# A change to a kernel

A Trainium2 kernel in raw Bass. Each change is traced through the code before it is run; then its result is given, and at the end why.

## The inputs

From the reference program:

~~~python
D_MODEL = 1024
BATCH = 1
SEQ = 256
DEPTH = 1
HEAD_DIM = 64
ROT_DIM = HEAD_DIM // 4
ROPE_THETA = 500000.0
NORM_EPS = 1e-6
NEG_INF = -1e30
BIG = 1e30
A_HEADS = 8
A_BLOCK = 256
A_TOPK = 3
A_QBLOCK = 64
B_HEADS = 8
B_KV_HEADS = 2
B_GROUP = B_HEADS // B_KV_HEADS
CMP_LEN = 32
CMP_STRIDE = 16
CMP_HIDDEN = 256
SLC_BLOCK = 64
SLC_TOPN = 16
WINDOW = 512
B_QBLOCK = 64
PEER_HEADS = 8
PEER_NKEYS = 128
PEER_N = PEER_NKEYS * PEER_NKEYS
PEER_QDIM = 256
PEER_HALF = PEER_QDIM // 2
PEER_TOPK = 16
PEER_CHUNK = 128
A_WIDTH = A_HEADS * HEAD_DIM
B_WIDTH = B_HEADS * HEAD_DIM
B_KV_WIDTH = B_KV_HEADS * HEAD_DIM
N_BRANCH = 2
IN_COLS = 3 * A_WIDTH + B_WIDTH + 6 * B_KV_WIDTH + 3 * B_HEADS + N_BRANCH * D_MODEL
DEPTH_2 = 2
N_MIXERS = 2
N_ATTN_LAYERS = (DEPTH_2 + 1) // 2
N_POOL_LAYERS = DEPTH_2 // 2
GRID_W = 64
EPS = 1e-6
N_HEADS = D_MODEL // HEAD_DIM
N_KV_HEADS = 4
GQA_GROUP = N_HEADS // N_KV_HEADS
Q_BLOCK = 128
ROPE_THETA_2 = 10000.0
ROPE_PAIRS = HEAD_DIM // 4
def setup_inputs(seed=0):
    out = dict(first_inputs(seed))
    for name, value in second_inputs(seed + 1).items():
        if name != "x":
            out[name + "_2"] = value
    return out
def setup_inputs(seed=0):
    import zlib
    import numpy as np
    out = dict(_drawn_inputs(seed))
    spreads = {}
    factors = {'b_merge': 2.994,
     'a_q_g': 4.592,
     'a_k_g': 3.921,
     'b_q_g': 3.898,
     'b_kc_g': 6.066,
     'b_ks_g': 5.519,
     'b_kw_g': 5.397,
     'cmp_pos_k': 4.72,
     'cmp_k_b1': 8.0,
     'cmp_k_b2': 8.0,
     'cmp_v_b1': 5.614,
     'cmp_v_b2': 3.386,
     'attn_norm_2': 4.946,
     'attn_q_gain_2': 8.0,
     'attn_k_gain_2': 7.574,
     'xattn_norm_2': 7.773,
     'mem_norm_2': 5.405,
     'ffn_conv_b_2': 3.004}
    for name, (base, spread) in spreads.items():
        noise = np.random.default_rng([zlib.crc32(name.encode()), seed]).standard_normal(out[name].shape)
        drawn = base * np.exp(spread * noise) if base else spread * noise
        out[name] = __import__('jax').numpy.asarray(drawn.astype(out[name].dtype))
    for name, factor in factors.items():
        out[name] = (out[name] * factor).astype(out[name].dtype)
    return out
~~~

## The kernel

This version passes the check below. Parts that the changes do not touch are left out, as marked.

~~~python
from contextlib import ExitStack
import numpy as np
import concourse.bass as bass
from concourse import mybir
F32 = mybir.dt.float32
F32R = mybir.dt.float32r
U32 = mybir.dt.uint32
BF16 = mybir.dt.bfloat16
ALU = mybir.AluOpType
ACT = mybir.ActivationFunctionType
AXX = mybir.AxisListType.X
P = 128
S = 256
T = S // P
D = 1024
KD = D // P
HD = 64
# ... lines 18 to 29 left out
PEER_HEADS, NKEYS, TOPK = 8, 128, 16
# ... lines 31 to 37 left out
GRID_W = 64
UNIT_COLS = 1024
ROT = 16
RAW = 8
NSPLIT = 4
# ... lines 43 to 64 left out
UNIT = {name: n for n, name in enumerate(UNITS)}
CHOICE = UNIT[("xk", 0, 0)]
# ... lines 67 to 69 left out
FIRST2 = UNIT[("xk", 1, 0)]
PRELOAD = 96
# ... lines 72 to 81 stand in the diff
GATES_BEHIND = {("scores", 0): (0, 3), ("scores", 1): (3, 4), ("turns", 1): (4, 5), ("scores", 3): (5, 6), ("turns", 3): (6, 7),
# ... lines 83 to 86 left out
def bank_groups():
# ... lines 88 to 100 left out
    out += [(("pq", g), "a") for g in range(3)]
# ... lines 102 to 107 stand in the diff
    for i in range(DEPTH2):
# ... lines 109 to 119 left out
GROUPS = bank_groups()
GROUP = {name: q for q, (name, _) in enumerate(GROUPS)}
RING = 4
def freed(q):
    who = GROUPS[q][1]
    return who, sum(1 for _, w in GROUPS[:q + 1] if w == who)
FILLED = {"attn": 0, "ffn0": 1, "x1": 3}
NORMS = ["norm1", "mem", "norm2", "attn", "x0", "ffn0", "pool", "x1", "ffn1", "final"]
TURNS = ["norm1", "mem0", "norm2", "mem1", "attn", "x0", "ffn0", "x1", "ffn1"]
GAINS_OF = TURNS + ["pool"]
BY_FACTORS = ("norm1", "norm2", "ffn1")
FIRST_TURN = {0: (0, 0), 1: (1, 0), 2: (2, 0), 6: (2, 1), 3: (3, 0), 7: (3, 1), 4: (6, 0), 5: (7, 0)}
FIRST_SIGNALS = {0: 1, 1: 2, 2: 3, 6: 3, 3: 4, 7: 4, 4: 5, 5: 6}
IN_HALVES = 2
SPREAD = ("norm2", "ffn1")
# ... lines 135 to 139 left out
    def __init__(self, at=0):
        self.at = at
# ... lines 142 to 145 left out
IDENT, EPSC, GAINS, IOTA = SM.take(P), SM.take(1), SM.take(len(GAINS_OF) * KD), SM.take(NKEYS)
# ... lines 147 to 154 left out
def block_stack(nc: bass.Bass, x, mem, weights, expert_u, expert_v, small, layer1, band, wide_gains, out):
    with ExitStack() as ctx:
        def sb(name, shape, dt=F32):
            return ctx.enter_context(nc.sbuf_tensor(name, shape, dt))
        def sem(name):
            return ctx.enter_context(nc.semaphore(name))
# ... lines 161 to 163 left out
        HT_room = sb("HT", [P, 2 * KD * S + 128], F32R)
        wsplit = sb("wsplit", [P, NSPLIT, 2, UNIT_COLS], F32R)
        root_table = stat[:, 10:11]
# ... lines 167 to 172 stand in the diff
            at = HT_BEGINS.get(name, 0)
            return HT_room[:, at:at + 2 * KD * S].rearrange("p (b k s) -> p b k s", b=2, k=KD)
        HT = HT_at("norm1")
        ident = smalls[:, IDENT]
        iota = smalls[:, IOTA]
# ... lines 178 to 183 left out
        def tensor(scope, name, *dims, dt=F32):
            return scope.enter_context(nc.sbuf_tensor(name, [P, *dims], dt))
        def area(t, cols, *dims, dt=None):
            v = t[:, cols.take(int(np.prod(dims)))]
            if dt is not None:
                v = v.bitcast(dt)
            names = " ".join(f"d{i}" for i in range(len(dims)))
            sizes = {f"d{i}": d for i, d in enumerate(dims)}
            return v.rearrange(f"p ({names}) -> p {names}", **sizes) if len(dims) > 1 else v
        def f32(ap):
            return ap.bitcast(F32)
# ... lines 195 to 217 left out
        c.at = 20 * S
        rtmp1 = area(attn1, c, 2, T, 8, ROT)
        c.at = 20 * S
# ... lines 221 to 225 left out
        c.at = 20 * S + 2048
# ... lines 227 to 259 left out
        pick = tensor(choice, "pick", 16 * S + T * PEER_HEADS * 2 * NKEYS + 6500)
# ... lines 261 to 263 left out
        srep = area(pick, c, 2, NKEYS)
# ... lines 265 to 268 left out
        tv = area(pick, c, T, PEER_HEADS, TOPK)
        ti = area(pick, c, T, PEER_HEADS, TOPK, dt=U32)
        tab = area(pick, c, 2, T * PEER_HEADS * TOPK, dt=U32)
        ptab = area(pick, c, 4 * T * PEER_HEADS * TOPK // 2, dt=BF16).rearrange("p (a t k h) -> p a t k h", a=4, t=T, k=TOPK)
        at16 = area(pick, c, T * PEER_HEADS * TOPK, dt=BF16).rearrange("p (s n) -> p s n", s=2)
# ... lines 274 to 295 stand in the diff
        H2 = tensor(second, "H2", T, D)
        inner = ExitStack()
# ... lines 298 to 333 left out
            return head_block(n, NORMED, projq, sq1, hstat1)
# ... lines 335 to 342 stand in the diff
                return raw0[:, slot, :] if slot < 4 else raw1a[:, slot - 4, :]
            return raw1b[:, slot, :] if slot < 4 else raw0[:, slot - 4, :]
# ... lines 345 to 347 left out
        w_landed = [sem(f"w_landed{s}") for s in range(RAW)]
        w_hi, w_freed = sem("w_hi_made"), sem("w_freed")
        w_lo_up0 = sem("w_lo_of_first_up_by_pool")
        w_lo_key1 = sem("w_lo_of_second_key_by_pool")
        w_lo_out, w_lo_cmp = sem("w_lo_out_by_vector"), sem("w_lo_odd_of_compression_by_vector")
# ... lines 353 to 365 stand in the diff
        bank_full = sem("bank_full")
        bank_freed = {"a": sem("bank_freed_by_scalar"), "d": sem("bank_freed_by_vector")}
        norm_half = sem("norm_half")
        warm_made, first_turned = sem("warm_tile_made"), sem("first_turned")
        half_hi, half_lo = sem("first_half_of_unit_hi"), sem("first_half_of_unit_lo")
        norm_sq, norm_root, norm_h, norm_t = sem("norm_sq"), sem("norm_root"), sem("norm_h"), sem("norm_t")
        norm_a, norm_d = sem("norm_hi_by_scalar"), sem("norm_lo_by_vector")
# ... lines 373 to 381 left out
        last_gate_full, cmp_value = sem("last_gate_full"), sem("cmp_value")
# ... lines 383 to 388 stand in the diff
        a_w, a_v = sem("a_weighted"), sem("a_times_v")
# ... lines 390 to 395 left out
        def bank(name):
            return PS[4 + GROUP[name] % RING]
        def wait_full(eng, name):
            eng.wait_ge(bank_full, sum(1 for n, _ in GROUPS[:GROUP[name] + 1] if n[0] not in ("ya", "yb", "y2", "pt2", "yx", "xvb", "held", "mt") and n != ("mg", 7)))
        def wait_freed(eng, name):
            who, count = freed(GROUP[name])
            if who == "x":
                eng.wait_ge(xvb_out[name[1]], 1)
            elif who == "n":
                eng.wait_ge(norm_d, KD * TURNS.index("mem0") + 2 * (name[1] + 1))
            elif who == "m":
                eng.wait_ge(last_gate_made, 4)
            elif who == "t":
                eng.wait_ge(t_out, JOBS["self"] + 2 * (name[1] + 1))
            else:
                eng.wait_ge(bank_freed[who], count)
# ... lines 412 to 415 left out
        def lo_made(u):
# ... lines 417 to 433 left out
            return w_lo_even, u // 2 + 1 - (1 if u > UP0 else 0) - (0 if u < CHOICE else (FIRST2 - CHOICE) // 2)
        def wait_expert_slot(eng, u):
            if u - FIRST2 < 3:
# ... lines 437 to 449 stand in the diff
                "win": lambda: ("win", at[0], 3), "qkv": lambda: ("qkv", at[0], 3), "xv1": lambda: ("xv1", at[0], 3), "mg": lambda: ("mg", 2 * at[0] + 1),
# ... lines 451 to 456 left out
        def units_of_turn(name):
            first = {"norm1": ("win", 0, 0), "norm2": ("wq", 0), "attn": ("qkv", 0, 0), "x": ("xq",), "ffn": ("ffu",)}
            key = first.get(name) or first.get(name[:-1])
# ... lines 460 to 462 left out
        def turned_chunk(name, c):
            b, half = (c % 4, c // 4) if name in SPREAD else (c // 2, c % 2)
# ... lines 465 to 467 left out
        def first_chunk(c):
            b, half = FIRST_TURN[c]
# ... lines 470 to 473 left out
        def tok(t):
            return slice(t * P, (t + 1) * P)
# ... lines 476 to 552 left out
        def _(sp):
            def load(n, u):
                sp.dma_start(sb_raw(u), weights[n]).then_inc(w_landed[u % RAW], 16)
            def load_turns(n0, n1):
                with sp.Fori(n0 // RAW, n1 // RAW) as i:
                    for s in range(RAW):
                        made, count = lo_made(n0 + s - RAW)
                        sp.wait_ge(made, i * (RAW // 2) + (count - n0 // 2))
                        load(i * RAW + s, n0 + s)
            def load_units(u0, u1):
# ... lines 563 to 576 stand in the diff
                load(u, u)
            sp.dma_start(smalls[:, SMALL1:], small[:, SMALL1:]).then_inc(in_more, 16)
# ... lines 579 to 639 stand in the diff
                    sp.dma_start(X2[:, n - 4, :], park[0][:, (n - 4) * D:(n - 3) * D]).then_inc(in_x2, 16)
                elif n < 10:
# ... lines 642 to 648 stand in the diff
            for t in range(T):
                sp.wait_ge(v_parked[t], 16)
            load_units(n, n + RAW)
            sp.dma_start(kv_in[:, :, :], park[1:3].rearrange("w p d -> p w d")).then_inc(in_kv, 16)
# ... lines 653 to 655 left out
            sp.wait_ge(k_parked, 32)
# ... lines 657 to 667 left out
        def _(pe):
            state = {"frees": 0}
            def mm(out, lhsT, rhs, start, stop, **kw):
                ins = pe.matmul(out, lhsT, rhs, start=start, stop=stop, **kw)
                if state["frees"]:
                    ins.then_inc(w_freed, 1)
                    state["frees"] = 0
                return ins
# ... lines 676 to 690 left out
            def tiles_of(w, **sizes):
                return lambda part: w(part).rearrange("p (k n) -> p k n", **sizes)
            def open_bank(name):
                q = GROUP[name]
                if q >= RING:
                    wait_freed(pe, GROUPS[q - RING][0])
                return PS[4 + q % RING]
# ... lines 698 to 1133 left out
            for m in range(8):
# ... lines 1135 to 1144 left out
                elif hp < 3:
# ... lines 1146 to 1148 left out
                    ins.then_inc(bank_full, 1)
                if t == 1:
                    feature_groups(("pq",), ("wq",), queries_behind(hp), HT)
            feature_tile(open_bank(("xk", 0, 0))[:, S:2 * S], ("xk", 0, 1), memT).then_inc(bank_full, 1)
            feature_groups(("xk", 0), ("xk", 0), range(1, 4), memT)
            wide("xv0", ("xv", 0), memT, KD, lambda k: None)
            turn_by_banks(memN, lambda n: pe.wait_ge(wide_out, 4 * WIDE.index("xv0") + n + 1))
# ... lines 1156 to 1179 stand in the diff
                        ins = mm3(PS[4 + 2 * t + h][:, :], lambda a: wexp[:, s % 2, a, tok(t)],
                                  lambda b: wsplit[:, s, b, h * 512:(h + 1) * 512], start, stop, skip_group_check=True)
                        if stop:
                            ins.then_inc(wide_done, 1)
# ... lines 1184 to 1202 stand in the diff
                    open_bank(("xk", 1, g))
                b = bank(("xk", 1, g))
# ... lines 1205 to 1208 left out
                if c == 1:
                    ins.then_inc(bank_full, 1)
            pe.wait_ge(wide_out, 4 * WIDE.index("peer") + GROUP["xk", 1, 0] % RING + 1)
# ... lines 1212 to 1284 left out
        def _(pool):
            def lo_turn(i, n0, slots):
                for s in slots:
                    pool.wait_ge(w_hi, i * RAW + (s + 1))
# ... lines 1289 to 1295 stand in the diff
                for w in range(2):
# ... lines 1297 to 1303 left out
            for u in range(UP0, UP2):
                pool.wait_ge(w_hi, u + 1)
                pool.tensor_tensor(wsplit[:, u % NSPLIT, 1, :], sb_raw(u), f32(wsplit[:, u % NSPLIT, 0, :]),
# ... lines 1307 to 1330 stand in the diff
                               f32(wsplit[:, (FIRST2 + 1) % NSPLIT, 0, :]), ALU.subtract).then_inc(lo_made(FIRST2 + 1)[0], 1)
        @block.scalar
        def _(act):
            split, limit, halves = [0], [FIRST2], [0]
            def split_to(u1):
                for u in range(split[0], min(u1, limit[0])):
                    act.wait_ge(w_landed[u % RAW], 16 * (u // RAW + 1))
# ... lines 1338 to 1405 left out
            def copy_bank(name, dst, width=512, rows=P, scale=1.0):
                full(name)
                src = bank(name)[0:rows, 0:width]
                if len(dst.shape) == 3:
                    src = src.rearrange("p (a b) -> p a b", a=dst.shape[1])
                act.activation(dst, src, ACT.Copy, scale=scale).then_inc(bank_freed["a"], 1)
# ... lines 1412 to 1576 left out
            act.activation(kout[:, 1, :], bank(("xk", 0, 0))[:, S:2 * S], ACT.Copy).then_inc(bank_freed["a"], 1)
            for g in range(1, 4):
                copy_bank(("xk", 0, g), kout[:, 2 * g:2 * g + 2, :])
# ... lines 1580 to 1641 stand in the diff
            split_to(FIRST2 + 4)
# ... lines 1643 to 1645 left out
            act.dma_start(park[3][:, 0:512], kout2[:, 0:2, :].rearrange("p k s -> p (k s)")).then_inc(k_parked, 16)
# ... lines 1647 to 1724 left out
        def _(dve):
# ... lines 1726 to 1736 left out
            def link(ins):
                ins.then_inc(chain, 1)
                links[0] += 1
                dve.wait_ge(chain, links[0])
# ... lines 1741 to 1792 left out
            def copy_bank(name, dst, src):
                full(name)
                dve.tensor_copy(dst, src).then_inc(bank_freed["d"], 1)
# ... lines 1796 to 2110 left out
            def by_rank(ap):
                return ap.rearrange("p t h k -> p t k h")
# ... lines 2113 to 2134 left out
            def pick():
# ... lines 2136 to 2146 left out
                for s in range(2):
                    half = slice(s * T * P, (s + 1) * T * P)
# ... lines 2149 to 2151 left out
            def top16(values, spare, v, ix):
                link(dve.max(v[:, 0:8], values))
                dve.max_index(ix[:, 0:8], v[:, 0:8], values)
                link(dve.match_replace(spare, v[:, 0:8], values, LOW))
# ... lines 2156 to 2164 stand in the diff
                for h in range(2 * (m // 2), 2 * (m // 2) + 2):
# ... lines 2166 to 2179 left out
            dve.tensor_tensor(tv[:, :, :, :], tv[:, :, :, :], gsum[:, 0, :, :].unsqueeze(3).to_broadcast([P, T, 8, TOPK]),
                              ALU.subtract).then_inc(gate_less, 1)
            norm_out("mem1", memT)
            pick_positions()
            pick()
# ... lines 2185 to 2243 stand in the diff
            for t in range(T):
                for h in range(2):
                    wait_wide_done(dve, "peer", t, h)
                    o = X2[:, t, h * 512:(h + 1) * 512]
                    dve.tensor_tensor(o, o, PS[4 + 2 * t + h][:, :], ALU.add).then_inc(wide_out, 1)
# ... lines 2249 to 2287 left out
                            dve.tensor_tensor(o, o, bank(("py", t, g2))[:, :], ALU.add).then_inc(pool_done, 1)
# ... lines 2289 to 2350 left out
    at = np.cumsum([0, 512, 512, 512, 512, 128, 128, 128, 128, 128, 128, 24])
# ... lines 2352 to 2393 left out
    row, col = np.floor(pos / GRID_W).astype(np.float32), (pos % GRID_W).astype(np.float32)
    ang = np.stack([row[:, None] * inv, col[:, None] * inv], axis=1)
    rope2 = np.stack([np.cos(ang), np.sin(ang)]).reshape(2, T, P, 2, 16).transpose(2, 0, 1, 3, 4)
    tokens = np.arange(S)
# ... lines 2398 to 2451 left out
        args.append(nc.dram_tensor(name, v.shape, F32, kind="ExternalInput").ap())
# ... lines 2453 to 2456 left out
~~~

## The check

Each version is built for the chip and then run in the instruction-level simulator with its race detector on. The run must end, and the outputs must be finite and agree with the reference within bounds. A version can fail by a data race, a semaphore race, a deadlock, NaN or inf, wrong values, a read of memory that it has not written, or a refusal by the build. The simulator fills memory that was never written with NaN and refuses most reads of bytes that still belong to an earlier tile. The race detector takes semaphore waits and drains, with what follows from them, as order. Queue order serves between TensorE's matmuls and transposes, except in the row-tile case below; on another engine it does not order a compute instruction's write after an earlier compute instruction's read, whatever the distance. It also counts as data races, when nothing orders them, two engines on one PSUM bank and 32-partition quadrant, reads included; two matmuls from different row tiles of one tiling mode into one bank and quadrant; and two Pool instructions in which different Q7 cores both read or both write the same 16 partitions, the cores being counted from each operand's start partition. A wait on an engine's compute instruction covers its earlier compute instructions. Most reads of SBUF or PSUM bytes last written under another tensor's name are refused, padding included.

## Change 1, to the kernel above

~~~diff
--- before.py
+++ after.py
@@ -72,10 +72,10 @@
 ALONE, ALONE_END = FIRST2, len(UNITS)
 EARLY = 12
 BULK = NKEYS - EARLY
-SHIFT = 16
-ZEROED = 16
-ZERO_BEHIND = {53: 11, 64: 1, 68: 1, 72: 1, 76: 1, 80: 1}
-ROWS = NKEYS * NKEYS * S
+KEPT = 4
+TOGETHER = 4
+HOT_GROUPS = S // TOGETHER
+FIRST_HOT, HOT_SPAN = 2, 112
 QK_ORDER = (0, 4, 1, 5, 2, 3, 6)
 CMP_ROWS = B_HEADS * N_CMP
 TURNED_SLOTS = {"ab": 4, "self": 2}
@@ -102,6 +102,7 @@
     for hp in range(4):
         out += [(("sc", m), "a") for m in (2 * hp, 2 * hp + 1)] + [(("pq", g), "a") for g in queries_behind(hp)]
     out += [(("xk", 0, g), "a") for g in range(4)] + [(("ua", e), "a") for e in range(EARLY)]
+    out += [(("et", m), "aad"[m]) for m in range(3)]
     out += [(("xk", 1, 0), "a")]
     out += [(("qkv", n, t), "da"[t]) for n in range(3) for t in range(T)]
     out += [(("xv1", 0, t), "a") for t in range(T)]
@@ -167,6 +168,9 @@
         ropeg = sb("ropeg", [P, 2, 4, T, 2, 16])
         act_e = sb("act_e", [P, 2, S])
         wexp = sb("wexp", [P, 2, 2, S], F32R)
+        under_raw0 = ExitStack()
+        hot_a = under_raw0.enter_context(nc.sbuf_tensor("hot_a", [P, 2, TOGETHER, NKEYS], F32R))
+        under_raw0.close()
         raw0 = sb("raw0", [P, 4, UNIT_COLS])
         PS = [ctx.enter_context(nc.psum_tensor(f"bank{b}", [P, 512], F32)) for b in range(8)]
         def HT_at(name):
@@ -274,22 +278,38 @@
         i16b = area(pick, c, TOPK * T * PEER_HEADS, dt=BF16).rearrange("p (j s t h) -> p j s t h", j=TOPK, s=2, t=T)
         onehot16 = pq[:, :, :].rearrange("p a t -> p (a t)").bitcast(BF16).rearrange("p (j n) -> p j n", j=TOPK)
         ex = area(pick, c, 2, T, TOPK * PEER_HEADS)
+        tvk = area(pick, c, T, TOPK, PEER_HEADS)
         gsum = area(pick, c, 2, T, PEER_HEADS)
-        tokens_of = area(pick, c, T)
-        assert c.at <= pick.shape[1], (c.at, pick.shape)
         memT_flat = f32(memT[:, :, :, :]).rearrange("p a k s -> p a (k s)")
         choice.close()
         first.close()
         run = ExitStack()
-        acts = tensor(run, "acts", NKEYS, S)
+        gates = tensor(run, "gates", NKEYS, S)
         run.close()
+        eT_parts = wexp[:, :, :, :].rearrange("p a b t -> p (a b) t")
+        eT = f32(eT_parts)
+        hot_b = wsplit[:, 0, :, :].rearrange("p r (t b n) -> p r t b n", t=TOGETHER, b=2)
+        iota_bank, ones_bank = PS[2][:, 0:NKEYS], PS[3][:, :].rearrange("p (t n) -> p t n", t=TOGETHER)
+        diagonal, warm_tile = act_e[:, 0, 0:P], act_e[:, 1, 0:P]
         ropeg_flat = ropeg[:, :, :, :, :, :].rearrange("p a b c d e -> p (a b c d e)")
-        row_of, gate_of = ropeg_flat[:, 0:T * P].bitcast(U32), ropeg_flat[:, T * P:2 * T * P]
-        first_gate_rows = [f32(wexp[:, 1, n, :]) for n in range(2)]
-        gate_rows = [f32(HT_room[:, n * S:(n + 1) * S]) for n in range(4)]
-        diagonal, warm_tile, zeros = act_e[:, 0, 0:P], act_e[:, 1, 0:P], act_e[:, 1, :]
-        def block_of(n):
-            return (n + SHIFT) % NKEYS
+        a_slots = [act_e[:, 0, :], act_e[:, 1, :], ropeg_flat[:, 0:S], ropeg_flat[:, S:2 * S]]
+        a_rows = [f32(HT_room[:, n * S:(n + 1) * S]) for n in range(4)]
+        def hot_block(g):
+            return FIRST_HOT + g * HOT_SPAN // HOT_GROUPS
+        def hot_groups_at(m):
+            return [g for g in range(HOT_GROUPS) if hot_block(g) == m]
+        def hot_banks(g):
+            return [PS[4 + (2 * g + n) % 4] for n in range(2)]
+        def u_slot(n):
+            return n % 3 + 1
+        def u_raw(n):
+            return sb_raw(n) if n < RAW else raw0[:, u_slot(n), :]
+        def u_landed(n):
+            return (first_landed[n], 16) if n < RAW else (landed[u_slot(n)], 16 * ((n - RAW) // 3 + 1))
+        def v_block(e):
+            return (e + NKEYS - KEPT) % NKEYS
+        def v_landed(e):
+            return landed[e % 4], 16 * (e // 4 + 1 + sum(1 for n in range(RAW, NKEYS) if u_slot(n) == e % 4))
         second = ctx.enter_context(ExitStack())
         raw1b = tensor(second, "raw1b", 4, UNIT_COLS)
         X2 = tensor(second, "X2", T, D)
@@ -335,8 +355,7 @@
         def head_block2(n):
             return head_block(n, (N_HEADS + N_KV) * HD, qkv, sq2, hstat2)
         park = nc.dram_tensor("parked", (7, P, 2048), F32).ap()
-        gate_table = nc.dram_tensor("gate_table", (ROWS, 1), F32).ap()
-        gate_blocks = gate_table.rearrange("(i p t) o -> i p (t o)", p=P, t=S)
+        a_park = nc.dram_tensor("acts_parked", (NKEYS, P, S), F32).ap()
         def sb_raw(u):
             slot = u % RAW
             if u < FIRST2:
@@ -353,13 +372,11 @@
         w_lo_alone, ropeg_made = sem("w_lo_odd_by_vector"), sem("rope_gains_made")
         w_lo_win, ropeg1_made, qcol_made = sem("w_lo_win_by_vector"), sem("rope_gains_of_layer1"), sem("query_gains_made")
         w_lo_even, w_lo_odd, w_lo_choice = sem("w_lo_by_vector"), sem("w_lo_by_pool"), sem("w_lo_even_by_pool")
-        early_landed = [sem(f"early_landed{n}") for n in range(RAW)]
+        first_landed = [sem(f"first_u_landed{n}") for n in range(RAW)]
         landed = [sem(f"expert_landed{s}") for s in range(4)]
-        g_landed = [sem(f"gates_landed{s}") for s in range(4)]
-        e_hi = sem("expert_hi_made")
-        u_lo_first, u_lo = sem("first_u_lo_by_pool"), sem("u_lo_by_vector")
-        v_lo_even, v_lo_odd = sem("v_lo_even_by_vector"), sem("v_lo_odd_by_pool")
-        zeroed, scattered = sem("table_zeroed"), sem("gates_scattered")
+        a_landed = [sem(f"acts_landed{s}") for s in range(4)]
+        e_hi, u_lo, v_lo = sem("expert_hi_made"), sem("u_lo_by_pool"), sem("v_lo_by_vector")
+        a_parked = sem("acts_parked_again")
         x_parked, k_parked, v_parked = sem("x_parked"), sem("k_parked"), [sem(f"v_parked{t}") for t in range(T)]
         m_parked, in_memT = sem("memT_parked"), sem("in_memT")
         in_k1, in_memk, pool_scaled = sem("in_k1"), sem("in_memk"), sem("pool_scaled")
@@ -383,6 +400,8 @@
         xvb_full, xvb_out = sem("memory_values_full"), [sem("memory_values_out_by_scalar"), sem("memory_values_out_by_vector")]
         t_full, t_out, y_full = sem("probsT_full"), sem("probsT_out"), sem("y_full")
         gate_less, gate_exp, ex_done = sem("gate_less"), sem("gate_exp"), sem("experts_done")
+        et_hi, iota_made, ones_made = sem("gates_hi_by_scalar"), sem("iota_in_bank"), sem("ones_made")
+        hot_made, hot_full, hot_out = sem("hot_made"), sem("hot_full"), sem("hot_out")
         a_full, a_lo = sem("a_full"), sem("a_low_half_copied")
         a_sum, a_gelu = sem("a_halves_added"), sem("a_gelu")
         a_mul, a_hi = sem("a_times_gates"), sem("a_hi_made")
@@ -437,13 +456,6 @@
                 eng.wait_ge(a_v, NKEYS - 3 + u - FIRST2)
             else:
                 wait_wide_done(eng, "peer", T - 1, 1)
-        def u_lo_made(n):
-            return (u_lo_first, n + 1) if n < EARLY else (u_lo, n - EARLY + 1)
-        def v_lo_made(e):
-            return (v_lo_odd if e % 2 else v_lo_even), e // 2 + 1
-        def wait_first_units_used(eng):
-            for u in (CHOICE - 2, FIRST2 - 2, FIRST2 - 1):
-                eng.wait_ge(*lo_made(u))
         def units_to(name):
             kind, at = name[0], name[1:]
             last = {
@@ -563,14 +575,6 @@
                 for u in range(u0, u1):
                     sp.wait_ge(*lo_made(u - RAW))
                     load(u, u)
-                    clear(ZERO_BEHIND.get(u, 0))
-            cleared = [0]
-            def clear(n):
-                rows = ROWS // ZEROED
-                for c in range(cleared[0], cleared[0] + n):
-                    part = gate_table[c * rows:(c + 1) * rows, :].rearrange("(i p t) o -> p i (t o)", p=P, t=S)
-                    sp.dma_start(part, zeros.unsqueeze(1).to_broadcast([P, NKEYS // ZEROED, S])).then_inc(zeroed, 16)
-                cleared[0] += n
             for t in range(T):
                 sp.dma_start(X1[:, t, :], x[0, tok(t), :]).then_inc(in_x[t], 16)
             for u in range(4):
@@ -579,61 +583,63 @@
             sp.dma_start(consts1, layer1).then_inc(in_layer1, 16)
             for u in range(4, RAW):
                 load(u, u)
-            sp.wait_ge(warm_made, 1)
-            load_units(RAW, FIRST2)
+            load_units(RAW, CHOICE + RAW)
+            load_turns(CHOICE + RAW, FIRST2)
             for n in range(RAW):
                 sp.wait_ge(*lo_made(FIRST2 - RAW + n))
-                sp.dma_start(sb_raw(n), expert_u[block_of(n)]).then_inc(early_landed[n], 16)
+                sp.dma_start(sb_raw(n), expert_u[n]).then_inc(first_landed[n], 16)
             for t in range(T):
                 sp.wait_ge(wide_out, 4 * WIDE.index("xv0") + 2 * (t + 1))
                 sp.dma_start(park[2][:, t * D:(t + 1) * D], Hp[:, t, :]).then_inc(v_parked[t], 16)
             sp.wait_ge(norm_d, KD * (TURNS.index("mem1") + 1))
             sp.dma_start(park[5:7].rearrange("w p d -> p w d"), memT_flat).then_inc(m_parked, 16)
-            def load_u(n, s, b):
-                sp.dma_start(raw0[:, s, :], expert_u[b]).then_inc(landed[s], 16)
-            def load_v(e, s):
-                sp.dma_start(raw0[:, s, :], expert_v[e]).then_inc(landed[s], 16)
-            def load_gates(e, s):
-                rows = first_gate_rows[e] if isinstance(e, int) and e < 2 else gate_rows[s]
-                sp.dma_start(rows, gate_blocks[e]).then_inc(g_landed[s], 16)
-            for n in range(RAW, EARLY + 4):
-                sp.wait_ge(*u_lo_made(n - 4 if n >= RAW + 4 else n - RAW))
-                load_u(n, n % 4, block_of(n))
-            with sp.Fori(EARLY // 4 + 1, (NKEYS - SHIFT) // 4) as i:
+            def park_a(n):
+                if n < EARLY:
+                    sp.wait_ge(bank_freed["a"], freed(GROUP["ua", n])[1])
+                else:
+                    sp.wait_ge(a_gelu, n - EARLY + 1)
+                sp.dma_start(a_park[n], a_slots[n % 4]).then_inc(a_parked, 16)
+            for n in range(RAW, NKEYS):
+                sp.wait_ge(u_lo, n - 2 if n >= RAW + 3 else u_slot(n) + 1)
+                sp.dma_start(raw0[:, u_slot(n), :], expert_u[n]).then_inc(landed[u_slot(n)], 16)
+                if n >= 6:
+                    park_a(n - 6)
+            def load_v(e, s, b):
+                sp.dma_start(raw0[:, s, :], expert_v[b]).then_inc(landed[s], 16)
+            def load_a(s, b):
+                sp.dma_start(a_rows[s], a_park[b]).then_inc(a_landed[s], 16)
+            for e in range(4):
+                if e == 0:
+                    sp.wait_ge(hot_full, HOT_GROUPS)
+                else:
+                    sp.wait_ge(u_lo, (0, NKEYS - 1, NKEYS, NKEYS - 2)[e])
+                load_v(e, e, v_block(e))
+                if e < 2:
+                    park_a(NKEYS - 6 + e)
+            sp.wait_ge(a_full, BULK)
+            sp.wait_ge(a_parked, 16 * (NKEYS - KEPT))
+            for e in range(4, 8):
+                sp.wait_ge(v_lo, e - 3)
+                load_v(e, e % 4, v_block(e))
+                load_a(e % 4, v_block(e))
+            def expert_inputs(e, s):
+                sp.wait_ge(v_lo, e - 3)
+                load_v(e, s, v_block(e))
+                sp.wait_ge(a_mul, e - 3)
+                load_a(s, v_block(e))
+            with sp.Fori(2, PRELOAD // 4) as i:
                 for s in range(4):
-                    sp.wait_ge(u_lo, i * 4 + (s - 4 - EARLY + 1))
-                    load_u(i * 4 + s, s, i * 4 + (s + SHIFT))
-            for n in range(NKEYS - SHIFT, NKEYS):
-                sp.wait_ge(*u_lo_made(n - 4))
-                load_u(n, n % 4, block_of(n))
-            for e in range(4):
-                sp.wait_ge(*u_lo_made(NKEYS - 4 + e))
-                load_v(e, e)
-                if e == 1:
-                    sp.wait_ge(scattered, 16 * T * P)
-                    load_gates(0, 0)
-                    load_gates(1, 1)
-            sp.wait_ge(a_full, BULK)
-            for e in range(2, 4):
-                load_gates(e, e)
-            def expert_inputs(e, s):
-                sp.wait_ge(*v_lo_made(e - 4))
-                load_v(e, s)
-                sp.wait_ge(a_mul, e - 3)
-                load_gates(e, s)
-            with sp.Fori(1, PRELOAD // 4) as i:
-                for s in range(4):
-                    sp.wait_ge(v_lo_odd if s % 2 else v_lo_even, i * 2 + (s // 2 - 1))
-                    load_v(i * 4 + s, s)
+                    sp.wait_ge(v_lo, i * 4 + (s - 3))
+                    load_v(i * 4 + s, s, i * 4 + (s - KEPT))
                     sp.wait_ge(a_mul, i * 4 + (s - 3))
-                    load_gates(i * 4 + s, s)
+                    load_a(s, i * 4 + (s - KEPT))
             sp.wait_ge(x_parked, 16)
             sp.wait_ge(m_parked, 16)
             for n in range((NKEYS - PRELOAD) // 2):
                 for e in range(PRELOAD + 2 * n, PRELOAD + 2 * n + 2):
                     expert_inputs(e, e % 4)
                 if n == 0:
-                    sp.wait_ge(a_mul, PRELOAD - 4)
+                    sp.wait_ge(a_mul, PRELOAD - 8)
                 if n < 4:
                     load(FIRST2 + n, FIRST2 + n)
                 elif n < 6:
@@ -642,7 +648,7 @@
                     sp.dma_start(memT2_flat[:, (n - 6) * 1024:(n - 5) * 1024],
                                  park[5 + (n - 6) // 2][:, (n - 6) % 2 * 1024:(n - 6) % 2 * 1024 + 1024]).then_inc(in_memT, 16)
             for s in range(4):
-                sp.wait_ge(*v_lo_made(NKEYS - 4 + s))
+                sp.wait_ge(v_lo, NKEYS - 3 + s)
                 load(FIRST2 + 4 + s, FIRST2 + 4 + s)
             n = FIRST2 + RAW
             sp.wait_ge(k_parked, 16)
@@ -1156,24 +1162,40 @@
             state["frees"] = True
             for n in range(EARLY):
                 b = open_bank(("ua", n))
-                pe.wait_ge(*u_lo_made(n))
-                w = tiles_of(lambda part: wsplit[:, n % 4, part, :], k=KD)
+                pe.wait_ge(u_lo, n + 1)
+                w = tiles_of(lambda part: wsplit[:, u_slot(n), part, :], k=KD)
                 for k in range(KD):
                     ins = mm3(b[:, 0:S], lambda a: w(a)[:, k, :], lambda c: HT[:, c, k, :], k == 0, k == KD - 1)
                 ins.then_inc(bank_full, 1)
-            def times_u(m, s):
-                pe.wait_ge(u_lo, m + 1)
-                if not isinstance(m, int) or m >= 2:
+            pe.wait_ge(ex_done, 1)
+            for m in range(3):
+                b = open_bank(("et", m))
+                for t in range(T):
+                    src = ex[:, m, t, :] if m < 2 else tvk[:, t, :, :].rearrange("p k h -> p (k h)")
+                    ins = pe.transpose(b[:, tok(t)], src, ident)
+                ins.then_inc(bank_full, 1)
+            def times_u(m):
+                pe.wait_ge(u_lo, m + EARLY + 1)
+                if m >= 2:
                     pe.wait_ge(a_sum, m - 1)
-                w = tiles_of(lambda part: wsplit[:, s, part, :], k=KD)
-                by_hi, by_lo = PS[s % 2][:, 0:S], PS[s % 2][:, :].rearrange("p (b n) -> p b n", b=2)
+                w = tiles_of(lambda part: wsplit[:, u_slot(m + EARLY), part, :], k=KD)
+                by_hi, by_lo = PS[m % 2][:, 0:S], PS[m % 2][:, :].rearrange("p (b n) -> p b n", b=2)
                 for k in range(KD):
                     mm(by_lo, w(0)[:, k, :], HT[:, :, k, :], k == 0, k == KD - 1, skip_group_check=True)
                 for k in range(KD):
                     ins = mm(by_hi, w(1)[:, k, :], HT[:, 0, k, :], False, k == KD - 1, skip_group_check=True)
                 ins.then_inc(a_full, 1)
-            def times_v(e, s, lo, start=False, stop=False):
-                pe.wait_ge(*lo)
+            def gate_products(g):
+                pe.wait_ge(hot_made, g + 1)
+                if g >= 2:
+                    pe.wait_ge(hot_out, 2 * (g - 1))
+                for j in range(TOGETHER):
+                    half = slice(j % 2 * 2 * NKEYS, (j % 2 + 1) * 2 * NKEYS)
+                    ins = mm(hot_banks(g)[j // 2][:, half], hot_a[:, g % 2, j, :],
+                             hot_b[:, g % 2, j, :, :].rearrange("p b n -> p (b n)"), True, True)
+                ins.then_inc(hot_full, 1)
+            def times_v(e, s, start=False, stop=False):
+                pe.wait_ge(v_lo, e + 1)
                 pe.wait_ge(a_w, e + 1)
                 for t in range(T):
                     for h in range(2):
@@ -1184,19 +1206,21 @@
                 if not stop:
                     ins.then_inc(a_v, 1)
             pe.wait_ge(norm_d, KD * (TURNS.index("mem1") + 1))
-            for m in range(4):
-                times_u(m, m)
-            with pe.Fori(1, BULK // 4) as i:
-                for s in range(4):
-                    times_u(i * 4 + s, s)
-            wait_freed(pe, ("ua", EARLY - 1))
+            for m in range(BULK):
+                for g in hot_groups_at(m):
+                    if g == 0:
+                        for n in range(3):
+                            wait_freed(pe, ("et", n))
+                    gate_products(g)
+                times_u(m)
+            pe.wait_ge(hot_out, 2 * HOT_GROUPS)
             for e in range(4):
-                times_v(e, e, v_lo_made(e), start=e == 0)
+                times_v(e, e, start=e == 0)
             with pe.Fori(1, NKEYS // 4 - 1) as i:
                 for s in range(4):
-                    times_v(i * 4 + s, s, (v_lo_odd if s % 2 else v_lo_even, i * 2 + (s // 2 + 1)))
+                    times_v(i * 4 + s, s)
             for e in range(NKEYS - 4, NKEYS):
-                times_v(e, e % 4, v_lo_made(e), stop=e == NKEYS - 1)
+                times_v(e, e % 4, stop=e == NKEYS - 1)
             pe.wait_ge(in_memT, 64)
             def mem_key(g, c):
                 if c == 0:
@@ -1289,7 +1313,7 @@
                     pool.tensor_tensor(wsplit[:, s % NSPLIT, 1, :], sb_raw(n0 + s), f32(wsplit[:, s % NSPLIT, 0, :]),
                                        ALU.subtract).then_inc(lo_made(n0 + s)[0], 1)
             odd = range(1, RAW, 2)
-            pool.memset(zeros, 0.0).then_inc(warm_made, 1)
+            pool.memset(warm_tile, 0.0).then_inc(warm_made, 1)
             pool.wait_ge(in_more, 16)
             for n in range(5):
                 gain = smalls[:, HG1][:, n * ROT:(n + 1) * ROT].rearrange("p (x j) -> p x j", x=2)
@@ -1307,24 +1331,9 @@
                                    ALU.subtract).then_inc(lo_made(u)[0], 1)
             with pool.Fori(CHOICE // RAW, FIRST2 // RAW) as i:
                 lo_turn(i, CHOICE, range(RAW))
-            for n in range(EARLY):
+            for n in range(NKEYS):
                 pool.wait_ge(e_hi, n + 1)
-                src = sb_raw(n) if n < RAW else raw0[:, n % 4, :]
-                pool.tensor_tensor(wsplit[:, n % 4, 1, :], src, f32(wsplit[:, n % 4, 0, :]), ALU.subtract).then_inc(u_lo_first, 1)
-            pool.wait_ge(zeroed, 16 * ZEROED)
-            pool.wait_ge(ex_done, 1)
-            for h in range(PEER_HEADS):
-                if h:
-                    pool.wait_ge(scattered, 16 * T * TOPK * h)
-                for t in range(T):
-                    for k in range(TOPK):
-                        n = t * P + k * PEER_HEADS + h
-                        pool.indirect_dma_start(gate_table, bass.IndirectOffsetOnAxis(row_of[:, n:n + 1], 0), gate_of[:, n:n + 1],
-                                                None, compute_op=ALU.add).then_inc(scattered, 16)
-            with pool.Fori(0, NKEYS // 4) as i:
-                for s in (1, 3):
-                    pool.wait_ge(e_hi, i * 4 + (NKEYS + s + 1))
-                    pool.tensor_tensor(wsplit[:, s, 1, :], raw0[:, s, :], f32(wsplit[:, s, 0, :]), ALU.subtract).then_inc(v_lo_odd, 1)
+                pool.tensor_tensor(wsplit[:, u_slot(n), 1, :], u_raw(n), f32(wsplit[:, u_slot(n), 0, :]), ALU.subtract).then_inc(u_lo, 1)
             pool.wait_ge(w_hi, FIRST2 + 2)
             pool.wait_ge(*lo_made(FIRST2))
             pool.tensor_tensor(wsplit[:, (FIRST2 + 1) % NSPLIT, 1, :], sb_raw(FIRST2 + 1),
@@ -1580,62 +1589,71 @@
             wait_freed(act, ("xk", 0, 3))
             act.dma_start(park[1], kout[:, :, :].rearrange("p k s -> p (k s)")).then_inc(k_parked, 16)
             split_to(FIRST2)
-            def first_part(s, turn, src=None):
+            def first_part(s, turn, src):
                 act.wait_ge(*turn)
-                act.activation(wsplit[:, s, 0, :], raw0[:, s, :] if src is None else src, ACT.Copy).then_inc(e_hi, 1)
+                act.activation(wsplit[:, s, 0, :], src, ACT.Copy).then_inc(e_hi, 1)
             def first_part_of_u(n):
-                if n < 4:
-                    act.wait_ge(w_freed, FIRST2 - NSPLIT + n + 1)
+                if n < 3:
+                    act.wait_ge(w_freed, FIRST2 - 2 + n)
+                elif n < EARLY + 3:
+                    wait_full(act, ("ua", n - 3))
                 else:
-                    wait_full(act, ("ua", n - 4))
-                if n < RAW:
-                    first_part(n % 4, (early_landed[n], 16), sb_raw(n))
+                    act.wait_ge(a_full, n - 3 - EARLY + 1)
+                first_part(u_slot(n), u_landed(n), u_raw(n))
+            def first_part_of_v(e):
+                if e == 0:
+                    act.wait_ge(hot_full, HOT_GROUPS)
+                elif e < 4:
+                    act.wait_ge(a_full, (0, BULK - 1, BULK, BULK - 2)[e])
                 else:
-                    first_part(n % 4, (landed[n % 4], 16 * (n // 4 - 1)))
-            for n in range(3):
+                    act.wait_ge(a_v, e - 3)
+                first_part(e % 4, v_landed(e), raw0[:, e % 4, :])
+            for n in range(2):
                 first_part_of_u(n)
             for t in range(T):
                 for h in range(2):
                     wait_wide_done(act, "xv0", t, h)
                     act.activation(Hp[:, t, h * 512:(h + 1) * 512], PS[2 * t + h][:, :], ACT.Copy).then_inc(wide_out, 1)
             norm_out("mem1", memT)
-            act.wait_ge(x_parked, 16)
+            first_part_of_u(2)
+            def wait_a_slot(n):
+                if n >= 4:
+                    act.wait_ge(a_parked, 16 * (n - 3))
             for n in range(EARLY):
-                if n == RAW:
-                    for t in range(T):
-                        act.wait_ge(v_parked[t], 16)
+                wait_full(act, ("ua", n))
+                wait_a_slot(n)
+                act.activation(a_slots[n % 4], bank(("ua", n))[:, 0:S], ACT.Gelu_apprx_tanh).then_inc(bank_freed["a"], 1)
                 first_part_of_u(n + 3)
-                wait_full(act, ("ua", n))
-                act.activation(acts[:, block_of(n), :], bank(("ua", n))[:, 0:S], ACT.Gelu_apprx_tanh).then_inc(bank_freed["a"], 1)
+                if n == 8:
+                    act.wait_ge(norm_d, KD * (TURNS.index("mem1") + 1))
+                    act.activation(iota_bank, iota, ACT.Copy).then_inc(iota_made, 1)
                 if n == 5:
                     act.wait_ge(gate_less, 1)
                     act.activation(tv[:, :, :, :], tv[:, :, :, :], ACT.Exp).then_inc(gate_exp, 1)
-            act.wait_ge(k_parked, 16)
-            act.wait_ge(m_parked, 16)
-            act.wait_ge(zeroed, 16 * ZEROED)
-            act.wait_ge(ex_done, 1)
-            def u_step(i, s, shift):
-                act.wait_ge(a_full, i * 4 + (s + 1))
-                act.activation(act_e[:, s % 2, :], PS[s % 2][:, S:2 * S], ACT.Copy).then_inc(a_lo, 1)
-                first_part((s + 3) % 4, (landed[(s + 3) % 4], i * 16 + 16 * ((EARLY + s + 3) // 4 - 1)))
-                act.wait_ge(a_sum, i * 4 + (s + 1))
-                act.activation(acts[:, bass.ds(i * 4 + (EARLY + s + shift), 1), :], act_e[:, s % 2, :].unsqueeze(1),
-                               ACT.Gelu_apprx_tanh).then_inc(a_gelu, 1)
-            wraps = (NKEYS - SHIFT - EARLY) // 4
-            with act.Fori(0, wraps) as i:
-                for s in range(4):
-                    u_step(i, s, SHIFT)
-            with act.Fori(wraps, BULK // 4) as i:
-                for s in range(4):
-                    u_step(i, s, SHIFT - NKEYS)
-            for j in range(3, 8):
-                if j >= 4:
-                    act.wait_ge(a_v, j - 3)
-                first_part(j % 4, (landed[j % 4], 16 * ((NKEYS + j) // 4 - 1)))
+            for m in range(2):
+                copy_bank(("et", m), eT_parts[:, m, :], S)
+            wait_full(act, ("et", 2))
+            act.activation(eT_parts[:, 2, :], bank(("et", 2))[:, 0:S], ACT.Copy).then_inc(et_hi, 1)
+            for m in range(BULK):
+                n = EARLY + m
+                a = a_slots[n % 4]
+                wait_a_slot(n)
+                act.wait_ge(a_full, m + 1)
+                act.activation(a, PS[m % 2][:, S:2 * S], ACT.Copy).then_inc(a_lo, 1)
+                if n + 3 < NKEYS:
+                    first_part_of_u(n + 3)
+                else:
+                    first_part_of_v(n + 3 - NKEYS)
+                act.wait_ge(a_sum, m + 1)
+                act.activation(a, a, ACT.Gelu_apprx_tanh).then_inc(a_gelu, 1)
+            for e in range(3, 8):
+                first_part_of_v(e)
+            before = v_landed(8)[1] - 2 * 16
+            assert all(v_landed(e)[1] == 16 * (e // 4) + (before if e % 4 == 0 else v_landed(e % 4)[1]) for e in range(8, NKEYS))
             with act.Fori(2, NKEYS // 4) as i:
                 for s in range(4):
                     act.wait_ge(a_v, i * 4 + (s - 3))
-                    first_part(s, (landed[s], i * 16 + 16 * (NKEYS // 4 - 1)))
+                    first_part(s, (landed[s], i * 16 + v_landed(s)[1]), raw0[:, s, :])
             limit[0] = len(UNITS)
             split_to(FIRST2 + 3)
             norm_sums_by_halves("attn", X2, H2, after_wide("peer"))
@@ -2156,9 +2174,6 @@
                 link(dve.max(v[:, 8:16], spare))
                 return dve.max_index(ix[:, 8:16], v[:, 8:16], spare)
             split_to(CHOICE)
-            link(dve.tensor_tensor(srep[:, 0, :], ident, iota, ALU.mult))
-            link(dve.tensor_reduce(tokens_of[:, 0:1], srep[:, 0, :], AXX, ALU.add))
-            link(dve.tensor_scalar(tokens_of[:, 1:2], tokens_of[:, 0:1], float(P), None, ALU.add))
             for m in range(8):
                 wait_freed(dve, ("sc", m))
                 t = m % 2
@@ -2185,59 +2200,84 @@
             dve.wait_ge(gate_exp, 1)
             link(dve.tensor_reduce(gsum[:, 0, :, :], tv[:, :, :, :], AXX, ALU.add))
             link(dve.reciprocal(gsum[:, 1, :, :], gsum[:, 0, :, :]))
-            link(dve.tensor_tensor(gate_of.rearrange("p (t k h) -> p t k h", t=T, k=TOPK), by_rank(tv[:, :, :, :]),
-                                   gsum[:, 1, :, :].unsqueeze(2).to_broadcast([P, T, TOPK, PEER_HEADS]), ALU.mult))
-            expert, key2 = (ex[:, m].rearrange("p t n -> p (t n)") for m in (1, 0))
-            link(dve.scalar_tensor_tensor(out=expert, in0=expert, scalar=float(NKEYS), in1=key2, op0=ALU.mult, op1=ALU.add))
+            dve.tensor_tensor(tvk[:, :, :, :], by_rank(tv[:, :, :, :]),
+                              gsum[:, 1, :, :].unsqueeze(2).to_broadcast([P, T, TOPK, PEER_HEADS]), ALU.mult).then_inc(ex_done, 1)
+            dve.wait_ge(et_hi, 1)
+            dve.tensor_tensor(eT_parts[:, 3, :], bank(("et", 2))[:, 0:S], eT[:, 2, :], ALU.subtract).then_inc(bank_freed["d"], 1)
+            for m in range(3):
+                wait_freed(dve, ("et", m))
+            dve.wait_ge(iota_made, 1)
+            dve.wait_ge(u_lo, RAW)
+            dve.wait_ge(x_parked, 16)
+            dve.wait_ge(k_parked, 16)
+            dve.wait_ge(m_parked, 16)
             for t in range(T):
-                ins = dve.tensor_scalar(row_of[:, tok(t)], ex[:, 1, t, :], float(S), tokens_of[:, t:t + 1], ALU.mult, ALU.add)
-            ins.then_inc(ex_done, 1)
-            def second_part(s, turn, made):
-                dve.wait_ge(e_hi, turn)
-                dve.tensor_tensor(wsplit[:, s, 1, :], raw0[:, s, :], f32(wsplit[:, s, 0, :]), ALU.subtract).then_inc(made, 1)
-            def add_halves(m, s):
+                dve.wait_ge(v_parked[t], 16)
+            def second_part(s, e):
+                dve.wait_ge(e_hi, e + (NKEYS + 1))
+                dve.tensor_tensor(wsplit[:, s, 1, :], raw0[:, s, :], f32(wsplit[:, s, 0, :]), ALU.subtract).then_inc(v_lo, 1)
+            def add_halves(m):
+                a = a_slots[(EARLY + m) % 4]
                 dve.wait_ge(a_lo, m + 1)
-                dve.tensor_tensor(act_e[:, s % 2, :], PS[s % 2][:, 0:S], act_e[:, s % 2, :], ALU.add).then_inc(a_sum, 1)
-            def weigh(e, s, turn):
-                dve.wait_ge(g_landed[s], turn)
-                if isinstance(e, int) and e < 2:
-                    dve.wait_ge(a_gelu, BULK - 1 + e)
-                a = acts[:, bass.ds(e, 1), :] if not isinstance(e, int) else acts[:, e:e + 1, :]
-                g = first_gate_rows[e] if isinstance(e, int) and e < 2 else gate_rows[s]
-                w = act_e[:, s % 2, :]
-                dve.tensor_tensor(w.unsqueeze(1), a, g.unsqueeze(1), ALU.mult).then_inc(a_mul, 1)
+                dve.tensor_tensor(a, PS[m % 2][:, 0:S], a, ALU.add).then_inc(a_sum, 1)
+            def make_hots(g):
+                tokens = slice(TOGETHER * g, TOGETHER * (g + 1))
+                all_keys = iota_bank.unsqueeze(1).to_broadcast([P, TOGETHER, NKEYS])
+                key = lambda row: eT[:, row, tokens].unsqueeze(2).to_broadcast([P, TOGETHER, NKEYS])
+                dve.tensor_tensor(ones_bank, all_keys, key(1), ALU.is_equal).then_inc(ones_made, 1)
+                if g >= 2:
+                    dve.wait_ge(hot_full, g - 1)
+                dve.tensor_tensor(hot_a[:, g % 2, :, :], all_keys, key(0), ALU.is_equal)
+                dve.wait_ge(ones_made, g + 1)
+                dve.tensor_tensor(hot_b[:, g % 2, :, :, :], ones_bank.unsqueeze(2).to_broadcast([P, TOGETHER, 2, NKEYS]),
+                                  eT[:, 2:4, tokens].rearrange("p b t -> p t b").unsqueeze(3).to_broadcast([P, TOGETHER, 2, NKEYS]),
+                                  ALU.mult).then_inc(hot_made, 1)
+            def gates_out(g):
+                dve.wait_ge(hot_full, g + 1)
+                for n, b in enumerate(hot_banks(g)):
+                    at = TOGETHER * g + 2 * n
+                    dve.tensor_reduce(gates[:, :, at:at + 2].rearrange("p i t -> p t i"),
+                                      b[:, :].rearrange("p (t b n) -> p t n b", t=2, b=2), AXX, ALU.add).then_inc(hot_out, 1)
+            def weigh(e, s, b, turn=0):
+                if isinstance(e, int) and e < KEPT:
+                    a = w = a_slots[e]
+                    dve.wait_ge(a_gelu, BULK - KEPT + e + 1)
+                else:
+                    a, w = a_rows[s], act_e[:, s % 2, :]
+                    dve.wait_ge(a_landed[s], turn)
+                g = gates[:, bass.ds(b, 1), :] if not isinstance(b, int) else gates[:, b:b + 1, :]
+                dve.tensor_tensor(w.unsqueeze(1), a.unsqueeze(1), g, ALU.mult).then_inc(a_mul, 1)
                 if not isinstance(e, int) or e >= 2:
                     dve.wait_ge(a_v, e - 1)
                 dve.wait_ge(a_mul, e + 1)
                 dve.tensor_copy(wexp[:, s % 2, 0, :], w).then_inc(a_hi, 1)
                 dve.wait_ge(a_hi, e + 1)
                 dve.tensor_tensor(wexp[:, s % 2, 1, :], w, f32(wexp[:, s % 2, 0, :]), ALU.subtract).then_inc(a_w, 1)
-            for n in range(EARLY, EARLY + 3):
-                second_part(n % 4, n + 1, u_lo)
-            with dve.Fori(0, BULK // 4 - 1) as i:
-                for s in range(4):
-                    add_halves(i * 4 + s, s)
-                    second_part((s + 3) % 4, i * 4 + (EARLY + s + 4), u_lo)
-            for m in range(BULK - 4, BULK):
-                if m == BULK - 1:
-                    weigh(0, 0, 16)
-                add_halves(m, m % 4)
-                if m == BULK - 4:
-                    second_part(3, NKEYS, u_lo)
-                elif m != BULK - 2:
-                    e = m - (BULK - 3)
-                    second_part(e, NKEYS + e + 1, v_lo_even)
-            for e in range(1, 8):
-                weigh(e, e % 4, 16 * (e // 4 + 1))
-                if e % 2:
-                    second_part((e + 3) % 4, NKEYS + e + 4, v_lo_even)
+            for m in range(BULK):
+                for g in hot_groups_at(m):
+                    gates_out(g)
+                add_halves(m)
+                for g in hot_groups_at(m + FIRST_HOT):
+                    make_hots(g)
+                if m == BULK - 3:
+                    dve.wait_ge(hot_out, 2 * HOT_GROUPS)
+                    second_part(0, 0)
+                    weigh(0, 0, v_block(0))
+                if m == BULK - 2:
+                    weigh(1, 1, v_block(1))
+                    second_part(1, 1)
+            second_part(2, 2)
+            for e in range(2, 8):
+                weigh(e, e % 4, v_block(e), 16 * (e // 4))
+                second_part((e + 1) % 4, e + 1)
             with dve.Fori(2, NKEYS // 4 - 1) as i:
                 for s in range(4):
-                    weigh(i * 4 + s, s, i * 16 + 16)
-                    if s % 2:
-                        second_part((s + 3) % 4, i * 4 + (NKEYS + s + 4), v_lo_even)
+                    weigh(i * 4 + s, s, i * 4 + (s - KEPT), i * 16)
+                    second_part((s + 1) % 4, i * 4 + (s + 1))
             for e in range(NKEYS - 4, NKEYS):
-                weigh(e, e % 4, 16 * (e // 4 + 1))
+                weigh(e, e % 4, v_block(e), 16 * (e // 4))
+                if e + 1 < NKEYS:
+                    second_part((e + 1) % 4, e + 1)
             split[0], limit[0] = FIRST2, len(UNITS)
             split_to(FIRST2 + 1)
             dve.wait_ge(in_x2, 32)
~~~

### Trace

**Step 1. The hunks in order.**
- Constants: `SHIFT`, `ZEROED` and `ROWS` go. `KEPT = 4`, `TOGETHER = 4`, `HOT_GROUPS = 64`, `FIRST_HOT, HOT_SPAN = 2, 112` arrive.
- `bank_groups`: three `et` groups, freed by a, a, d, before `("xk", 1, 0)`.
- `hot_a`: 4096 bytes per partition under `raw0` slot 0.
- Views: `tvk`, `gates`, `eT_parts` on `wexp`, `hot_b` on `wsplit` slot 0, `iota_bank` on PS[2], `ones_bank` on PS[3], `a_slots`, `a_rows`.
- DRAM: `a_park` replaces the gate table. Semaphores include `a_parked`, `hot_made`, `hot_full`, `hot_out` and `ones_made`.
- SP: no clearing, expert_u from block 8 on through slots 1 to 3, activations parked, expert_v shifted by `KEPT`.
- PE: transposes of `ex` and `tvk`, then `gate_products` inside an unrolled `times_u` loop.
- Pool: makes all u low parts; the scatter is gone.
- ACT: writes `a_slots`, copies `et` and iota.
- DVE: `make_hots`, `gates_out`, and a new `weigh` order.

**Step 2. Is the gate arithmetic right?** The old row was `(ex[1]*128 + ex[0])*256 + token`, so ex[1] is the block and ex[0] the partition. Now `hot_a` compares iota with `key(0)` and becomes `lhsT`, so its key is the output partition. `hot_b` compares with `key(1)`, which lands in the free dimension. `gates[:, i, token]` has the same meaning. Row order k, h agrees between `ex` and `tvk`. The mapping is sound.

**Step 3. Are the operands legal?** The first compare reads PSUM `iota_bank` and SBUF `eT`. The multiply reads PSUM `ones_bank` and SBUF `eT`. Each has one PSUM input, as the Trainium skill's PSUM page requires. Patterns have at most three free dimensions. Each product writes 256 fp32 columns in one bank. The second `start=True` in a bank clears bits, not data, and neither half accumulates later. No refusal is seen here.

**Step 4. Do the overlays collide?** `hot_a` lies on `raw0` slot 0, last used by unit 0. DVE waits `u_lo` 8 before its first write, and Pool's unit 0 follows `e_hi` 1, so both readers are done. The v load into slot 0 waits `hot_full` 64. `hot_b` lies in `wsplit` slot 0, which u units avoid because `u_slot` gives 1, 2, 3. Its v use waits the same `hot_full` 64. These places are ordered.

**Step 5. Are the ring banks free for the products?** Group 0 takes PS[4], PS[5]; group 1 takes PS[6], PS[7]. PE waits for all three `et` frees before group 0. The ACT frees of `et` 0 and 1 follow its read of `ua` 11, covering the fourth bank. `gate_products(g)` for g >= 2 waits `hot_out` 2(g-1), the two reductions of group g-2. `times_v` waits 128. Ring use holds.

**Step 6. The schedule of hot groups.** `hot_block(g) = 2 + g*112//64`: 2, 3, 5, 7, 9, 10, ..., 112. DVE makes group g at m = block - 2 and reduces it at m = block. Group 0 is made at m=0, group 1 at m=1, group 2 at m=3. `gates_out(0)` is at m=2.

**Step 7. Who protects `ones_bank` from being overwritten?** It has one copy. In `make_hots(0)` the multiply reads it and increments `hot_made` to 1. `make_hots(1)` then writes it with no wait inside the function before that write; its wait on `ones_made` comes later. The only wait between is `add_halves(1)`, on `a_lo` 2.

Does `a_lo` 2 imply `hot_made` 1? ACT makes it after `a_full` 2 and after `a_sum` 1. `a_sum` 1 belongs to `add_halves(0)`, which precedes `make_hots(0)`. PE's `times_u(1)` waits only `u_lo` 14; its first `hot_made` wait is at m=2. Pool and SP take nothing from that multiply. So nothing reaches back to it. The stated rule gives DVE queue order no force for a write after an earlier read: a data race on PS[3] at m=1.

**Step 8. Do other groups share it?** `make_hots(2)` at m=3 follows `gates_out(1)`, whose `hot_full` 2 implies `hot_made` 2. That trip is ordered. Groups 4 and 5 are made at m=7 and m=8, and `gates_out(4)` comes at m=9. `a_lo` 9 reaches only `a_sum` 8, before `make_hots(4)`. The hole recurs at every one-step spacing.

**Step 9. Does parking count out?** SP runs `for n in range(RAW, NKEYS)` with `park_a(n - 6)`, so its first trip, n=8, parks 2 and its last, n=127, parks 121. Then e=0, 1 park 122 and 123. That is 122 parks, and blocks 0 and 1 are never parked. SP waits for `16 * (NKEYS - KEPT)` = 1984, while 122 * 16 = 1952. ACT meets it too: `wait_a_slot(126)` wants 16 * 123 = 1968. ACT stops at m=114, a certain hang, late in the loop. `a_park[0]` and `[1]` would also be read unwritten.

**Step 10. Is `a_parked` itself a clean counter?** ACT at n=4 waits 16 while parks 2 and 3 may both be in flight. The skill's DMA page says two in-flight DMAs sharing one semaphore can fill a count together. Partial increments of park 3 could help meet 16. Whether the detector treats same-queue increments this way is not shown, so this ranks as possible. Step 9's count does not depend on it.

**Step 11. The remaining order.** `weigh(0)` at m=113 needs `a_gelu` 113, and gelu 112 follows `add_halves(112)`, so it adds no cycle. The iota copy waits for `norm_d` before taking PS[2], and PE's `times_u` stays on PS[0] and PS[1].

**Step 12. Weighing.** Two faults hold on every schedule: the unordered rewrite of `ones_bank` at m=1, and the missing two parks, which stop ACT at m=114. The race is met more than a hundred blocks earlier. The shared `a_parked` counter is a possible semaphore race a little before it. The forecast is a data race on PS[3], with the hang as the nearest alternative.

Verdict before the run: it fails with a data race (chance of passing: 2 in 100).

### Result

The version failed with a semaphore race.

~~~text
SemaphoreRace: Activation (I-12237) waits for semaphore $151 acts_parked_again >= 16, which can be met by SP (I-306) (incremented it to 16) and also by SP (I-310) (incremented it to 32): on hardware the wait may pass after either.
~~~

## Trying a fix

Step 10 found it: Activation's wait for `acts_parked_again` >= 16 is block 4's `wait_a_slot`, and SP's I-306 and I-310 are parks 2 and 3, both in flight. One counter per slot is needed. Blocks 0 and 1 (step 9) and `ones_bank` (steps 7, 8) need mending too.

~~~diff
--- before.py
+++ after.py
@@ -377,5 +377,5 @@
         a_landed = [sem(f"acts_landed{s}") for s in range(4)]
         e_hi, u_lo, v_lo = sem("expert_hi_made"), sem("u_lo_by_pool"), sem("v_lo_by_vector")
-        a_parked = sem("acts_parked_again")
+        a_parked = [sem(f"acts_parked_again{s}") for s in range(4)]
         x_parked, k_parked, v_parked = sem("x_parked"), sem("k_parked"), [sem(f"v_parked{t}") for t in range(T)]
         m_parked, in_memT = sem("memT_parked"), sem("in_memT")
@@ -599,5 +599,7 @@
                 else:
                     sp.wait_ge(a_gelu, n - EARLY + 1)
-                sp.dma_start(a_park[n], a_slots[n % 4]).then_inc(a_parked, 16)
+                sp.dma_start(a_park[n], a_slots[n % 4]).then_inc(a_parked[n % 4], 16)
+            for n in range(RAW - 6):
+                park_a(n)
             for n in range(RAW, NKEYS):
                 sp.wait_ge(u_lo, n - 2 if n >= RAW + 3 else u_slot(n) + 1)
@@ -618,5 +620,6 @@
                     park_a(NKEYS - 6 + e)
             sp.wait_ge(a_full, BULK)
-            sp.wait_ge(a_parked, 16 * (NKEYS - KEPT))
+            for s in range(4):
+                sp.wait_ge(a_parked[s], 16 * ((NKEYS - KEPT) // 4))
             for e in range(4, 8):
                 sp.wait_ge(v_lo, e - 3)
@@ -1619,5 +1622,5 @@
             def wait_a_slot(n):
                 if n >= 4:
-                    act.wait_ge(a_parked, 16 * (n - 3))
+                    act.wait_ge(a_parked[n % 4], 16 * (n // 4))
             for n in range(EARLY):
                 wait_full(act, ("ua", n))
@@ -2225,4 +2228,6 @@
                 all_keys = iota_bank.unsqueeze(1).to_broadcast([P, TOGETHER, NKEYS])
                 key = lambda row: eT[:, row, tokens].unsqueeze(2).to_broadcast([P, TOGETHER, NKEYS])
+                if g:
+                    dve.wait_ge(hot_made, g)
                 dve.tensor_tensor(ones_bank, all_keys, key(1), ALU.is_equal).then_inc(ones_made, 1)
                 if g >= 2:
~~~

Park n now follows ACT's wait for park n-4 on the same counter, so each count has one meaning. Blocks 0 to 123 give 31 parks per slot, which the final waits expect. `hot_made` g orders the rewrite of `ones_bank` after its reader. Parks 0 and 1 need only units already loaded, so no cycle is added. Three more semaphores and a fault beyond block 4, so far unreached, are the remaining risks; a pass is somewhat more likely than not. Chance of passing: 66 in 100.

The patched version passed the check.

The run confirms that the patched version, which was not run on a chip, passes. One semaphore per slot cures the reported race. The edits for blocks 0 and 1 and for `ones_bank` rest on recounted code; no run tested either alone. The patch keeps the parking scheme, but puts SP's load of `expert_u[8]` behind the parks of blocks 0 and 1. Those two parks could stand elsewhere before block 4.

## Why change 1 failed

The deciding rule is the message's: a count must be reachable only through the transfer it stands for. The Trainium skill's DMA page agrees: completion is not FIFO, and each in-flight slot needs its own semaphore. Before the change every block had its own place in `acts`, so no park had to free a slot.

A chip could overwrite data that is still being read. At n=6, parks 2 to 5 can be issued (64 increments) and ACT wants 48. Nothing orders one DMA engine against another, so twelve engines may have finished their shares of all four parks and four engines none. Park 2 is then still unread in part when its slot is overwritten.

The trace in hindsight. Step 10 reached the reported wait but called it only possible, and step 12 ranked it below the `ones_bank` race. It had the overlap of parks 2 and 3 right; its doubt was whether the detector counts increments from one queue this way, and the message shows that it does. The printed code shows the overlap: `park_a(3)` waits for `bank_freed["a"]`, incremented by ACT before the block 4 wait, and SP never waits for park 2 before issuing park 3. Step 10 also did not match counts to slots: at n=4, 16 means park 2, while the slot holds block 0.

Step 9's count recounts correctly: 120 + 2 = 122 parks give 1952, short of 1968 and 1984. That hang was not run. The patched version parks blocks 0 and 1 before the loop, so it lacks it.

Step 7's race on `ones_bank` also follows from the printed waits and the check's stated rule, but was not run. `dve.wait_ge(hot_made, g)` closes it in the patched version. Step 12 placed it first although the block 4 wait stands earlier, before ACT's bulk loop.

To carry over. When several DMAs increment one semaphore, list for each wait the increments that its count does not include. Such an increment is safe if it is ordered after the wait, or after the increments that the wait counted. If it is ordered after neither, the count identifies no transfer. Check too that the count names the transfer that used that slot.
